# A change to a kernel

A Trainium2 kernel in Tile. Each change is traced through the code before it is run; then its result is given, and at the end why.

## The inputs

From the reference program:

~~~python
D_MODEL = 1024
BATCH = 1
SEQ = 256
DEPTH = 2
CTX_LEN = 256
GRID_W = 64
HEAD_DIM = 64
GROUP_WIDTH = D_MODEL // 4
QB = 128
ROPE_THETA = 10000.0
EPS = 1e-6
NEG = -1e30
F32 = jnp.float32
A_HEADS = GROUP_WIDTH // HEAD_DIM
A_QK = HEAD_DIM // 2
A_V = HEAD_DIM
B_HEADS = GROUP_WIDTH // HEAD_DIM
B_KV_HEADS = B_HEADS // 2
C_HEADS = GROUP_WIDTH // HEAD_DIM
C_Q_RANK = (3 * D_MODEL) // 16
C_KV_RANK = D_MODEL // 8
C_NOPE = HEAD_DIM
C_ROPE = HEAD_DIM // 2
C_V = HEAD_DIM
D_HEADS = GROUP_WIDTH // HEAD_DIM
D_KV_HEADS = D_HEADS // 2
WINDOW = 128
N_EXPERTS = 16
N_EXPERT_GROUPS = 4
EXPERTS_PER_GROUP = N_EXPERTS // N_EXPERT_GROUPS
TOP_K = 2
D_EXPERT = D_MODEL // 4
ALPHA = (2 * DEPTH) ** 0.25
BETA = (8 * DEPTH) ** -0.25
IN_COLS = sum(IN_SPLITS)
kernel_name = 'hybrid_parallel_head_groups_dit_moe'
~~~

The reference program's inputs, by name, type and shape:

~~~text
x: float32 [1, 256, 1024]
c: float32 [1, 1024]
ctx: float32 [1, 256, 1024]
c_ctx: float32 [1024]
w_ada: float32 [2, 1024, 6144]
b_ada: float32 [2, 6144]
w_in: float32 [2, 1024, 2144]
w_out: float32 [2, 1024, 1024]
diff_lambda_q1: float32 [2, 32]
diff_lambda_k1: float32 [2, 32]
diff_lambda_q2: float32 [2, 32]
diff_lambda_k2: float32 [2, 32]
diff_subln_g: float32 [2, 64]
gqa_q_norm_g: float32 [2, 64]
gqa_k_norm_g: float32 [2, 64]
mla_q_norm_g: float32 [2, 192]
mla_kv_norm_g: float32 [2, 128]
mla_w_uq: float32 [2, 192, 384]
mla_w_ukv: float32 [2, 128, 512]
swa_sink: float32 [2, 4]
ln1_g: float32 [2, 1024]
ln1_b: float32 [2, 1024]
ln2_g: float32 [2, 1024]
ln2_b: float32 [2, 1024]
router_w: float32 [1024, 16]
router_bias: float32 [16]
exp_w_gate: float32 [2, 16, 1024, 256]
exp_w_up: float32 [2, 16, 1024, 256]
exp_w_down: float32 [2, 16, 256, 1024]
~~~

## The kernel

This version passes the check below. Parts that the changes do not touch are left out, as marked.

~~~python
import math
from contextlib import ExitStack, contextmanager, nullcontext
import numpy as np
import concourse.bass as bass
import concourse.tile as tile
from concourse import mybir
from concourse.masks import make_identity
F32 = mybir.dt.float32
F32R = mybir.dt.float32r
BF16 = mybir.dt.bfloat16
I32 = mybir.dt.int32
AF = mybir.ActivationFunctionType
OP = mybir.AluOpType
AX = mybir.AxisListType
PSUM = bass.MemoryType.PSUM
DRAM = bass.MemoryType.DRAM
P = 128
D = 1024
KT = D // P
DEPTH = 2
SEQ = 256
CTX = 256
GRID_W = 64
THETA = 10000.0
EPS = 1e-6
ALPHA = (2 * DEPTH) ** 0.25
BIG = 1e30
NG = 4
EPG = 4
DE = 256
XW = D + EPG
CTX_TILES, LAT_TILES = (0, 1), (2, 3)
A_SC, B_SC, C_SC, D_SC = 32 ** -0.5, 64 ** -0.5, 96 ** -0.5, 64 ** -0.5
def _rope_table(rot):
    n = rot // 4
    inv = np.float32(THETA) ** (-np.arange(n, dtype=np.float32) / np.float32(n))
    t = np.arange(SEQ)
    ar = (t // GRID_W).astype(np.float32)[:, None] * inv
    ac = (t % GRID_W).astype(np.float32)[:, None] * inv
    cos = np.concatenate([np.cos(ar), np.cos(ar), np.cos(ac), np.cos(ac)], 1)
    sin = np.concatenate([np.sin(ar), np.sin(ac)], 1)
    both = np.concatenate([cos, -sin, sin], 1).astype(np.float32)
    return both.reshape(2, P, 2 * rot).transpose(1, 0, 2)
def shape_constants():
    rope = np.concatenate([_rope_table(32), _rope_table(64)], 2)
    k = np.arange(P)
    w0 = np.where(k[None, :] <= k[:, None], 0.0, -BIG)
    w1 = np.where(k[None, :] >= k[:, None], 0.0, -BIG)
    win = np.stack([w0, w1], 1).astype(np.float32)
    rows = np.zeros((P, 8), np.float32)
    for j in range(4):
        rows[32 * j:32 * j + 32, j] = A_SC
    for j in range(2):
        rows[64 * j:64 * j + 64, 4 + j] = B_SC
    blk = np.zeros((P, P), np.float32)
    blk[:64, :64] = 1.0 / 64
    blk[64:, 64:] = 1.0 / 64
    before = (k[:, None] < k[None, :]).astype(np.float32)
    small = np.zeros((P, 64), np.float32)
    small[:, 0:4] = 4 - np.arange(4)
    small[:, 4:8] = np.arange(4)
# ... lines 62 to 68 stand in the diff
        "k_iota": k[None, :].astype(np.float32),
# ... lines 70 to 75 stand in the diff
class Rows:
    def __init__(self, n, x, s, cols):
        self.n, self.x, self.s, self.cols = n, x, s, cols
class Net:
    def __init__(self, ctx, tc, I, out, dbg=None):
        self.tc, self.nc, self.I, self.out = tc, tc.nc, I, out
        self.dbg = dbg or {}
        pool = lambda name, bufs, **k: ctx.enter_context(tc.tile_pool(name=name, bufs=bufs, **k))
        self.cp = pool("const", 1)
        self.small = pool("small", 4)
        self.up = pool("u", 11)
        self.rp = pool("raw", 4)
        self.hp = pool("h", 8)
        self.pp = pool("p", 6)
        self.pj = pool("pj", 3)
        self.ps = pool("ps", 1, space=PSUM)
        self.dr = pool("dr", 1, space=DRAM)
        self.flip = 0
        self.hold = None
        self.scatters = []
    def u(self, shape, dt, name):
        return self.up.tile(shape, dt, name=name, tag="u")
    def h(self, shape, name, dt=F32):
        return self.hp.tile(shape, dt, name=name, tag="h")
    def p(self, shape, name, dt=F32):
        return self.pp.tile(shape, dt, name=name, tag="p")
    def raw(self, shape, name):
        return self.rp.tile(shape, F32, name=name, tag="raw")
    def sm(self, shape, name, dt=F32, bufs=None):
        return self.small.tile(shape, dt, name=name, bufs=bufs)
    def pa(self, name):
        return self.ps.tile([P, 512], F32, name=name, tag="a", bufs=2)
    def pw(self, name):
        return self.ps.tile([P, 512], F32, name=name, tag="w", bufs=2)
    def pt(self, name):
        return self.ps.tile([P, 4, P], F32, name=name, tag="t", bufs=2)
    def po(self, name):
        return self.ps.tile([P, 512], F32, name=name, tag="o", bufs=2)
# ... lines 114 to 116 left out
    def copy(self, out, in_):
        self.flip ^= 1
        (self.nc.vector.tensor_copy if self.flip else self.nc.scalar.copy)(out, in_)
    def rstd(self, ss, n, scale, name):
        nc = self.nc
        v = self.sm([P, n], name + "v")
        nc.vector.tensor_scalar(v, ss, scale, EPS, op0=OP.mult, op1=OP.add)
        r = self.sm([P, n], name + "r")
        nc.gpsimd.tensor_tensor(r, v, self.mhalf[:, :n], OP.pow)
        return r
    def ln_rows(self, x):
        nc = self.nc
        st = self.sm([P, 2, 6], "bst")
        for h in range(2):
            nc.vector.bn_stats(st[:, h, :], x[:, h * 512:(h + 1) * 512])
        mv = self.sm([P, 2], "bmv")
# ... lines 133 to 137 left out
    def ln_sums(self, x, total):
        nc = self.nc
        m = self.sm([P, 2], "lnm")
        nc.vector.tensor_scalar(m[:, 0:1], total, -1.0 / D, None, op0=OP.mult)
        nc.vector.tensor_scalar(m[:, 1:2], total, 1.0 / D, None, op0=OP.mult)
        sq = self.pj.tile([P, D], BF16, name="lnsq", tag="pj")
        ss = self.sm([P, 1], "lnss")
        self.last_sq = nc.scalar.activation(sq, x, AF.Square, bias=m[:, 0:1], accum_out=ss)
        return m[:, 1:2], self.rstd(ss, 1, 1.0 / D, "ls")
# ... lines 147 to 156 left out
    def split(self, hi, lo, src, after=None):
        if after is not None:
            with self.tc.issue_after(after.ins):
                self.nc.scalar.copy(hi, src)
        else:
            self.nc.scalar.copy(hi, src)
        self.nc.vector.tensor_sub(lo, src, hi.bitcast(F32))
    def mm3(self, out, a, b, start, stop):
        mm = self.nc.tensor.matmul
        mm(out, a[0], b[0], start=start, stop=False)
        mm(out, a[0], b[1], start=False, stop=False)
        return mm(out, a[1], b[0], start=False, stop=stop)
    @contextmanager
    def ordered(self, last=None):
        cur, tc = self.nc.cur_bb, self.tc
        last = {} if last is None else last
        n0 = len(cur.bb.instructions)
        yield
        assert self.nc.cur_bb is cur
        held = {getattr(self.nc, e).engine for e in ("tensor", "vector", "scalar", "gpsimd")}
        free = {d.ins.name for d in self.scatters}
        for i in cur.bb.instructions[n0:]:
            if i.engine in held:
                if i.engine in last:
                    tc.add_manual_dep(i, last[i.engine], mybir.DependencyInfo(
# ... lines 182 to 184 left out
    def consts(self):
        nc, cp, I = self.nc, self.cp, self.I
        nc.scalar.preload_act_table_set("natural_log_exp_and_others")
        self.ident = cp.tile([P, P], F32, name="ident")
# ... lines 189 to 201 left out
        nc.scalar.activation(e, cin, AF.Exp, scale=-1.0)
# ... lines 203 to 212 left out
    def consts2(self):
        nc, cp, I = self.nc, self.cp, self.I
# ... lines 215 to 225 left out
        self.before = cp.tile([P, P], BF16, name="before")
# ... lines 227 to 236 left out
        self.Y = self.dr.tile([7 * P, D], F32, name="Y")
    def ada_load(self, l, i, ks, al=None):
        nc, I = self.nc, self.I
# ... lines 240 to 252 left out
    def ada_mm(self, acc, ts, ks, stop, row=None):
# ... lines 254 to 257 left out
    def ada_lead(self, l, h, mod):
        nc, I = self.nc, self.I
# ... lines 260 to 284 left out
        ps = self.pt("adat")
# ... lines 286 to 294 left out
    def ada_rest(self, l, i, acc, b):
        nc = self.nc
        row = b
# ... lines 298 to 311 left out
    def ada_split(self, l, i):
# ... lines 313 to 320 left out
        def ahead():
            for k in range(k0, KT):
                ts.extend(self.ada_load(l, i, [k], None if k == k0 else self.u))
# ... lines 324 to 327 left out
        def end():
# ... lines 329 to 334 left out
    def bc_ada(self, l, i, half, streams, al=None):
        t = self.u([P, 2, D], F32, "bc") if al is None else al([P, 2, D], "bc")
        for s in streams:
            self.bc_row(t[:, s:s + 1], l, s, i, half)
        return t
# ... lines 340 to 372 left out
    def unit_rows(self, out, x, mean, r):
        nc = self.nc
        nb = self.sm([P, 1], "nb")
        nc.vector.tensor_scalar(nb, mean, r, -1.0, op0=OP.mult, op1=OP.mult)
        nc.scalar.activation(out, x, AF.Identity, scale=r, bias=nb)
# ... lines 378 to 382 left out
    def next_xT(self, xT, xn, i, mod):
# ... lines 384 to 386 left out
        for h in range(2):
            ps = self.pt("xT")
            t = self.pj.tile([P, 4, P], F32, name="xm", tag="pj")
            for k in range(4):
                kk = 4 * h + k
                nc.tensor.transpose(ps[:, k, :], xn[:, kk * P:(kk + 1) * P], self.ident)
            for k in range(4):
                kk = 4 * h + k
# ... lines 395 to 402 left out
        held = [self.h([P, 4, 256], "xnT") for _ in range(2)]
# ... lines 404 to 410 left out
    def w_half(self, l, segs, h, wide=False):
        W = self.I["w_in"][l]
# ... lines 413 to 415 left out
        for c0, n in segs:
# ... lines 417 to 419 left out
            if self.hold:
                self.wait_for(d, self.hold)
        self.hold = None
        his, los = [], []
        if wide:
            hl = [self.u([P, 4, width], F32R, n) for n in ("whi", "wlo")]
# ... lines 426 to 435 left out
    def project(self, xT, W, tiles, width, post, alone=False):
# ... lines 437 to 536 left out
        pt = self.pt("kat")
# ... lines 538 to 540 left out
    def post_BDkv(self, i, ps):
# ... lines 542 to 547 left out
        nb = self.head_norm(sb, 2, self.gk)
# ... lines 549 to 555 left out
        pt = self.pt("kbt")
# ... lines 557 to 564 left out
        pt = self.pt("qpt")
# ... lines 566 to 579 left out
        pt = self.pt("qat")
# ... lines 581 to 610 left out
        pt = self.pt("cqt")
# ... lines 612 to 627 left out
        pt = self.pt("qct")
# ... lines 629 to 640 left out
        pt = self.pt("krt")
# ... lines 642 to 644 left out
    def post_krT(self, ps):
# ... lines 646 to 648 left out
        for i in CTX_TILES:
            pt = self.pt("krb")
            nc.tensor.transpose(pt[:, 0, :], kr[:, i * P:(i + 1) * P], self.ident)
            self.post_kr(i, pt[:, 0, 96:128])
    def post_ckv(self, ps):
        nc = self.nc
        t = self.pj.tile([P, 512], F32, name="ckv", tag="pj")
        nc.scalar.copy(t, ps)
        sq = self.pj.tile([P, 512], F32, name="ckvs", tag="pj")
        nc.scalar.activation(sq, ps, AF.Square)
        pm = self.pa("ckvm")
# ... lines 660 to 662 left out
        nc.scalar.activation(r, r, AF.Exp, scale=-0.5)
# ... lines 664 to 666 left out
        for h in range(4):
            pk = self.pa("pkn")
            nc.tensor.matmul(pk[0:64, :], wk[:, h, 0, :], n, start=True, stop=True)
            self.copy(self.kC[0:64, h, :], pk[0:64, :])
        for i in range(4):
            pv = self.pa("pvc")
            nc.tensor.matmul(pv[:, :256], n[:, i * P:(i + 1) * P], wk[:, :, 1, :], start=True, stop=True)
            self.copy(self.vC[:, i, :], pv[:, :256])
    def layer_params(self, l):
        nc, I, cp = self.nc, self.I, self.cp
        row = lambda n, w: I[n][l:l + 1, :].to_broadcast([P, w])
        col = lambda n, o, w: I[n][l, o:o + w].rearrange("(p o) -> p o", o=1)
        self.gq = cp.tile([P, 64], F32, name="gq")
        self.gk = cp.tile([P, 64], F32, name="gk")
        nc.scalar.dma_start(self.gq, row("gqa_q_norm_g", 64))
        nc.scalar.dma_start(self.gk, row("gqa_k_norm_g", 64))
        self.sink = cp.tile([P, 4], F32, name="sink")
        nc.scalar.dma_start(self.sink, row("swa_sink", 4))
        lam = cp.tile([P, 4, 32], F32, name="lamv")
        for j, n in enumerate(("q1", "k1", "q2", "k2")):
            nc.scalar.dma_start(lam[:, j, :], row("diff_lambda_" + n, 32))
        lp = self.sm([P, 2, 32], "lamp", bufs=1)
        nc.vector.tensor_mul(lp, lam[:, 0::2, :], lam[:, 1::2, :])
        ls = self.sm([P, 2], "lams")
        nc.vector.tensor_reduce(ls, lp, axis=AX.X, op=OP.add)
# ... lines 692 to 706 left out
        nc.scalar.dma_start(self.wuq[:, 0, :], I["mla_w_uq"][l, 0:P, :])
        nc.scalar.dma_start(self.wuq[0:64, 1, :], I["mla_w_uq"][l, P:192, :])
        nc.gpsimd.tensor_scalar_mul(self.wuq[:, 0, :], self.wuq[:, 0, :], gcq[:, 0:1])
        nc.gpsimd.tensor_scalar_mul(self.wuq[0:64, 1, :], self.wuq[0:64, 1, :], gcq[0:64, 1:2])
        self.wukv = cp.tile([P, 512], F32, name="wukv")
        nc.scalar.dma_start(self.wukv, I["mla_w_ukv"][l])
    def front(self, l, xT, first, fill):
        every, qt = (0, 1, 2, 3), self.qt
        self.kv_tiles_A()
        if first:
            out = [(self.pa if n % 2 else self.pw)("pw") for n in range(4)]
            for h in range(2):
                w = first(h)
                for n, i in enumerate(every):
                    self.project_half(out[n], xT, w, i, 512, h)
# ... lines 722 to 728 stand in the diff
            W2 = self.w_chunk(l, [(0, 256), (768, 256)])
        self.project(xT, W2, qt, 512, self.post_AqBq, True)
        W = {}
        def load(n, segs):
            W[n] = self.w_chunk(l, segs)
        def units(n, tiles, width, post):
            return [f for i in tiles for f in self.project_units(xT, W[n], i, width, post, self.pw)]
        def mix(a, n):
            out, b = [], [fill.pop(0) for _ in range(min(n, len(fill)))]
            while a or b:
                if a and (not b or len(a) >= len(b)):
                    out.append(a.pop(0))
                else:
                    out.append(b.pop(0))
            return out
        load("BD", [(1024, 256), (1888, 256)])
        self.fill(fill, 5)
        self.kv_tiles_BD()
        work_A = mix(units("BD", every, 512, self.post_BDkv), 6) + \
            [lambda: load("q", [(1632, 256), (1280, 192), (1600, 32)])]
        work_B = lambda: mix(units("q", qt, 480, self.post_DqC), 6) + [lambda: load("c", [(1472, 160)])]
        pc, pr = [], []
        prep = self.route_prep(l)
        take = lambda n: [fill.pop(0) for _ in range(min(n, len(fill)))]
        wo = [lambda: self.load_w_out(l)]
        both = lambda *f: lambda: [g() for g in f]
        def work_D():
            kv = [lambda h=h: self.project_T(pc, xT, W["c"], 0, 0, 512, h) for h in range(2)]
            kv.append(lambda: self.post_ckv(pc[0]))
            if l == 0:
                return take(4)+kv+take(4)+wo
            kr = [lambda h=h: self.project_T(pr, xT, W["c"], 32, 0, 256, h) for h in range(2)]
            kr.append(lambda: self.post_krT(pr[0]))
# ... lines 762 to 772 left out
    def scores(self, q, k, i, window):
        nc = self.nc
        nk = 256 if i in CTX_TILES else 512
        s = self.pa("S")
        sl = self.qs(i)
        edge = window and i in LAT_TILES
# ... lines 779 to 783 left out
    def probs(self, t):
# ... lines 785 to 790 left out
        t.P = self.p([P, 2, 512], "P")
        t.nm = nm = self.sm([P, 2], "nm")
        S = []
        for j in range(2):
            s, nk = self.scores(*qk(j), i, kind == "D")
            S.append(s)
            nc.vector.tensor_reduce(nm[:, j:j + 1], s[:, :nk], axis=AX.X, op=OP.max, negate=True)
# ... lines 798 to 802 left out
        for j in range(2):
            self.last_exp = nc.scalar.activation(t.P[:, j, :nk], S[j][:, :nk], AF.Exp, bias=nm[:, j:j + 1],
                                                 accum_out=t.l[:, j:j + 1])
# ... lines 806 to 861 left out
            t = self.pj.tile([P, 512], F32, name="on", tag="pj")
# ... lines 863 to 878 left out
    def attend(self, l, phases):
        steps = []
        for kind, work, before in phases:
# ... lines 882 to 892 left out
        due, last, jobs = {}, {}, []
        at = lambda n, f, *a: due.setdefault(n, []).append(lambda: f(*a))
# ... lines 895 to 918 left out
    def residual(self, x, y, gate, out, mul=None, sums=False):
        nc = self.nc
        mul = mul or nc.vector.tensor_mul
        tot = self.sm([P, 4], "restot", bufs=8) if sums else None
        for h in range(2):
            s = slice(h * 512, (h + 1) * 512)
            t = self.pj.tile([P, 512], F32, name="rest", tag="pj")
            mul(t, y[h], gate[:, s])
            nc.vector.scalar_tensor_tensor(out[:, s], x[:, s], ALPHA, t, op0=OP.mult, op1=OP.add,
                                           **({"accum_out": tot[:, h:h + 1]} if sums else {}))
        if sums:
            nc.vector.tensor_tensor(tot[:, 2:3], tot[:, 0:1], tot[:, 1:2], OP.add)
            return tot, self.ln_sums(out, tot[:, 2:3])
    def load_w_out(self, l):
        self.W = W = [[None] * 2 for _ in range(2)]
        for n in range(2):
            for h in range(2):
# ... lines 936 to 938 left out
                if n == 0:
                    hl = [self.u([P, 4, 512], F32R, m) for m in ("wohi", "wolo")]
                    self.split_w(hl[0], hl[1], t, ON, lambda a: ONP)
                    W[n][h] = [[a[:, k, :] for a in hl] for k in range(4)]
                else:
                    W[n][h] = []
                    for q in range(2):
                        hl = [self.h([P, 2, 512], m, F32R) for m in ("wohi", "wolo")]
                        self.split_w(hl[0], hl[1], t[:, 2 * q:2 * q + 2, :], ON, lambda a: ONP)
                        W[n][h] += [[a[:, k, :] for a in hl] for k in range(2)]
    def out_proj(self, l, xs, tiles):
        nc, W = self.nc, self.W
        T = len(tiles)
        streams = (0, 1) if T == 4 else (0,)
# ... lines 953 to 960 left out
        self.ready = []
        self.route_start(T)
        if T == 4:
            ahead, run, rest = self.ada_late
            ahead()
        toks = [Rows(n, xs[i], 0 if i in LAT_TILES else 1, self.qs(i)) for n, i in enumerate(tiles)]
        end = toks[-1]
        with self.ordered():
# ... lines 969 to 1015 left out
            n0 = T - 2
# ... lines 1017 to 1030 left out
    def out_half(self, k, W, c, kinds="ABCD"):
# ... lines 1032 to 1038 left out
    def rows_residual(self, k, c):
# ... lines 1040 to 1045 left out
        self.nc.vector.scalar_tensor_tensor(k.x[:, s], k.x[:, s], ALPHA, t, op0=OP.mult, op1=OP.add,
                                            accum_out=k.tot[:, c:c + 1])
# ... lines 1048 to 1110 left out
    def route_prep(self, l):
        nc, I, T = self.nc, self.I, len(self.qt)
        streams = (0, 1) if T == 4 else (0,)
        S = len(streams)
        self.T = T
        kse = [P, S, KT, 16]
        rw = self.rw[:, None].to_broadcast(kse)
        mul = nc.gpsimd.tensor_mul
        at = {}
# ... lines 1120 to 1122 left out
        def begin():
            at["t"], at["n"] = self.cp.tile([P, 512], F32, name="rprep", tag="wukv" if T == 4 else "wuq"), 0
            at["rows"] = rows = self.pj.tile([48, P], F32, name="rvec", tag="pja", bufs=2)
# ... lines 1126 to 1132 left out
            nc.tensor.transpose(pt[:, 0, :nr], at["rows"][:nr, :], self.ident[:nr, :nr])
# ... lines 1134 to 1140 left out
        def sums(src):
            at["part"] = part = space(32).rearrange("p (s e) -> p s e", s=2)[:, :S]
            self.red(part, src.rearrange("p s k e -> p s e k"), OP.add)
# ... lines 1144 to 1168 left out
        self.th = self.ar(T, 16)
# ... lines 1170 to 1173 left out
        self.scatters, self.hx, self.slots = [], [], {}
        self.iota = self.ar(P)
        self.nc.scalar.dma_start(self.iota, self.I["k_iota"].to_broadcast([P, P]))
    def ar(self, *shape):
        n = int(np.prod(shape))
        ap = self.arena[:, self.taken:self.taken + n]
        self.taken += n
        assert self.taken <= 2048
        names = " ".join("abc"[:len(shape)])
        return ap if len(shape) == 1 else ap.rearrange(f"p ({names}) -> p {names}", **dict(zip("abc", shape)))
    def red(self, o, a, op):
        self.nc.vector.tensor_reduce(o, a, axis=AX.X, op=op)
# ... lines 1186 to 1190 left out
        self.last_tanh = nc.scalar.activation(self.th[:, k.n, :], k.z, AF.Tanh, scale=0.5)
# ... lines 1192 to 1195 left out
    def route_choose(self, n0):
        nc, kc, ar = self.nc, self.kc, self.ar
        tt, ts, red = nc.vector.tensor_tensor, nc.vector.tensor_scalar, self.red
        two = slice(n0, n0 + 2)
        th, og = self.th[:, two, :], self.ogb[:, two, :]
# ... lines 1201 to 1203 left out
        (gt, eq), mask, own, gj, den = self.wide, ar(8, 4), ar(2, 4, 4), ar(2, 4), ar(2)
# ... lines 1205 to 1220 left out
        first = [lambda: None, lambda: None, lambda: None,
# ... lines 1222 to 1231 left out
    def route_weights(self, n0):
        nc = self.nc
        tt, ts, red = nc.vector.tensor_tensor, nc.vector.tensor_scalar, self.red
        og, gt, sg, mask, own, gj, den = self.pick
        put = lambda q: ts(self.hx[n0 + q][:, D:XW], gj[:, q, :], den[:, q:q + 1], 0.5, op0=OP.mult, op1=OP.mult)
        return [lambda: red(mask, gt, OP.add),
                lambda: ts(mask, mask, float(2), None, op0=OP.is_lt),
# ... lines 1239 to 1244 left out
    def route_count(self, n0):
        nc = self.nc
        self.pc = pc = self.pa("pcnt")
        for q in range(2):
            o = pc[:, 4 * q:4 * q + 4]
            nc.tensor.matmul(o, self.before, self.ogb[:, n0 + q, :], start=True, stop=(n0 + q == 0))
            for e in range(n0 + q):
                nc.tensor.matmul(o, self.ones_b, self.ogb[:, e, :], start=False, stop=(e == n0 + q - 1))
    def route_slot(self, n0):
        nc, kc, ar = self.nc, self.kc, self.ar
        tt = nc.vector.tensor_tensor
        two, pc = slice(n0, n0 + 2), self.pc
        val, slot, pick = self.val[:, two, :], ar(2), ar(2, 4)
        self.slots[n0] = slot
        return [lambda: tt(val, pc[:, 0:8].rearrange("p (t g) -> p t g", t=2), kc[:, None, 24:28].to_broadcast([P, 2, 4]), OP.add),
                lambda: tt(pick, val, self.ogb[:, two, :], OP.mult),
                lambda: self.red(slot, pick, OP.add),
                lambda: nc.vector.tensor_copy(self.xslot[:, two], slot)]
    def route_send(self, n0):
        for q in range(2):
            d = self.nc.gpsimd.indirect_dma_start(
                out=self.X[:, :], out_offset=bass.IndirectOffsetOnAxis(ap=self.xslot[:, n0 + q:n0 + q + 1], axis=0),
                in_=self.hx[n0 + q], in_offset=None)
            for e in self.scatters:
                self.tc.declare_no_dep(d.ins, e.ins, reason="each token has a row of its own")
            self.scatters.append(d)
    @staticmethod
    def weave(*lists):
        lists = [list(x) for x in lists]
        while any(lists):
            for x in lists:
                if x:
                    x.pop(0)()
    def route_sum(self):
        self.ptot = self.pa("ptot")
        for n in range(self.T):
            self.nc.tensor.matmul(self.ptot[:, 0:4], self.ones_b, self.ogb[:, n, :], start=(n == 0), stop=(n == self.T - 1))
    def route_rank(self):
        nc, kc, T, ar = self.nc, self.kc, self.T, self.ar
        tt, stt, ts = nc.vector.tensor_tensor, nc.vector.scalar_tensor_tensor, nc.vector.tensor_scalar
        desc, iota4 = kc[:, 0:4], kc[:, 4:8]
        self.tot = tot = ar(4)
        nc.vector.tensor_copy(tot, self.ptot[:, 0:4])
        self.metai = self.small.tile([P, 16], I32, name="metai", bufs=1)
        if T < 4:
            return
        key, self.rank, self.R, t16, gid = ar(4), ar(4), ar(4, 4), ar(4, 4), ar(4)
        stt(key, tot, 4.0, desc, op0=OP.mult, op1=OP.add)
        tt(t16, key[:, None, :].to_broadcast([P, 4, 4]), key[:, :, None].to_broadcast([P, 4, 4]), OP.is_gt)
        self.red(self.rank, t16, OP.add)
        tt(self.R, self.rank[:, None, :].to_broadcast([P, 4, 4]), iota4[:, :, None].to_broadcast([P, 4, 4]), OP.is_equal)
        tt(t16, self.R, iota4[:, None, :].to_broadcast([P, 4, 4]), OP.mult)
        self.red(gid, t16, OP.add)
        ts(self.metai[:, 4:8], gid, 512.0, None, op0=OP.mult)
        nc.vector.tensor_copy(self.metai[:, 0:4], gid)
    def route_slots(self):
        nc, kc, T, ar = self.nc, self.kc, self.T, self.ar
# ... lines 1302 to 1308 stand in the diff
            self.red(base, t16, OP.add)
            ts(cap, self.rank, 0.0, float(P), op0=OP.is_equal, op1=OP.mult)
            nc.vector.tensor_scalar_add(cap, cap, float(P))
        else:
            nc.vector.tensor_copy(base, kc[:, 32:36])
            nc.vector.memset(cap, float(P))
        over = ar(4)
        tt(over, tot, cap, OP.subtract)
        ts(nx, over, 0.0, None, op0=OP.is_gt)
        stt(nx, over, float(P), nx, op0=OP.is_gt, op1=OP.add)
        tt(t16, nx[:, None, :].to_broadcast([P, 4, 4]), low, OP.mult)
# ... lines 1320 to 1326 stand in the diff
        tt(pre, self.val, bT(kc[:, 24:28]), OP.subtract)
        tt(val, pre, bT(cap), OP.is_lt)
        tt(val, val, bT(dlt), OP.mult)
        tt(val, val, bT(xbase), OP.add)
        tt(val, val, pre, OP.add)
        tt(val, val, self.ogb, OP.mult)
# ... lines 1333 to 1338 stand in the diff
            tt(x1, xb, nx, OP.add)
            ts(x1, x1, float(x), None, op0=OP.is_gt)
            stt(x1, xb, float(x), x1, op0=OP.is_le, op1=OP.mult)
            stt(row, xb, -float(P), cap, op0=OP.mult, op1=OP.add)
            stt(row, row, float(x * P), kc[:, 24:28], op0=OP.add, op1=OP.add)
# ... lines 1344 to 1361 stand in the diff
        nc = self.nc
        oh = [self.ar(P) for _ in range(2)]
        for n in range(2):
            self.picked = nc.vector.tensor_scalar(oh[n], self.iota, self.slots[0][:, n:n + 1], None, op0=OP.is_equal)
        hl = self.u([P, 2, KT, P], F32R, "xbhl")
        hi, lo = hl[:, 0], hl[:, 1]
        for q in range(2):
            pt = self.pt("xbp")
            for k in range(4):
                for n in range(2):
                    nc.tensor.matmul(pt[:, k, :], self.hx[n][:, (4 * q + k) * P:(4 * q + k + 1) * P], oh[n],
                                     start=(n == 0), stop=(n == 1))
            self.split(hi[:, 4 * q:4 * q + 4, :], lo[:, 4 * q:4 * q + 4, :], pt)
        pg = self.pa("gtp")
        for n in range(2):
            nc.tensor.matmul(pg[:, :4], oh[n], self.hx[n][:, D:XW], start=(n == 0), stop=(n == 1))
        gt = self.sm([P, 4], "gt", bufs=8)
        nc.vector.tensor_copy(gt, pg[:, :4])
        return hi, lo, gt
    def weight(self, t, w, e, *idx):
        self.nc.sync.dma_start(t, w[(e, *idx)] if isinstance(e, int) else
                               w[(bass.ds(e, 1), *idx)].rearrange("o p t n -> (o p) t n"))
    def split2(self, hi, lo, src, cut, after):
        with self.tc.issue_after(after.ins) if after else nullcontext():
            self.nc.scalar.copy(hi, src)
        n = src.shape[1]
        for eng, a, b in ((self.nc.vector, 0, cut), (self.nc.gpsimd, cut, n)):
            if b > a:
                eng.tensor_sub(lo[:, a:b], src[:, a:b], hi[:, a:b].bitcast(F32))
    def quarter(self, t, name, cut, after):
# ... lines 1392 to 1414 stand in the diff
                between()
        t = self.raw([P, 2, D], "edn")
        self.weight(t, I["exp_w_down"][l].rearrange("e (t p) n -> e p t n", p=P), e)
        t = t.rearrange("p f (c n) -> p (f c) n", c=2)
        down = lambda after: self.quarter(t[:, 0:2], "edn", 2, after) + self.quarter(t[:, 2:4], "edn", 1, after)
        return W, down if late else down(after)
    def weights_in(self, l, e, h, after):
        t = self.raw([P, 4, 512], "egu")
        for c, n in enumerate(("exp_w_gate", "exp_w_up")):
            self.weight(t[:, :, 256 * c:256 * c + 256], self.I[n][l].rearrange("e (h t p) n -> e h p t n", p=P, t=4), e, h)
# ... lines 1425 to 1472 stand in the diff
            base = [load(4 + r, 12 * P, engines=[ET.Activation if r else ET.SP]) for r in range(NG)]
            xrows = [[b, b + P] if r == 0 else [b] for r, b in enumerate(base)]
# ... lines 1475 to 1522 stand in the diff
            if mod is None:
                nc.sync.dma_start(self.out[0, (i - 2) * P:(i - 1) * P, :], xs[i])
            else:
                if i in LAT_TILES:
                    nc.sync.dma_start(self.xd[i - 2], xs[i])
                got[n] = self.next_norm(xs[i], tot[:, 3:4])
# ... lines 1529 to 1535 stand in the diff
            for k, f in enumerate(stages):
                if 0 <= t - k < len(tiles):
                    f(t - k, tiles[t - k])
    def wait_for(self, a, b):
        self.tc.add_manual_dep(a.ins, b.ins.name, mybir.DependencyInfo(
            mybir.DependencyClass.Sync, mybir.DependencyReason.DATA), reason="keeps the queue free for the rows")
    def load_x(self, tiles, after=None):
        xs = {}
        with self.tc.issue_after(after.ins) if after else nullcontext():
            for i in tiles:
                xs[i] = self.p([P, D], "x")
                if self.l:
                    src = self.xd[i - 2]
                else:
                    src = self.I["ctx" if i < 2 else "x"][0, (i % 2) * P:(i % 2 + 1) * P, :]
                self.nc.scalar.dma_start(xs[i], src)
        return xs
    def run(self):
# ... lines 1554 to 1557 left out
        xs = self.load_x((0, 1, 2, 3))
# ... lines 1559 to 1561 left out
        held = {1: self.hold_xT(xs, CTX_TILES), 0: self.hold_xT(xs, LAT_TILES)}
# ... lines 1563 to 1565 left out
        def first(h):
# ... lines 1567 to 1574 left out
        for l in range(DEPTH):
            last = l == DEPTH - 1
            tiles = LAT_TILES if last else (0, 1, 2, 3)
            self.qt, self.q0 = tiles, tiles[0]
            self.nq = len(tiles) * P
            self.groups = (LAT_TILES,) if last else (CTX_TILES, LAT_TILES)
# ... lines 1581 to 1588 left out
                fill = [self.zero_fill] + self.ada_units(0, 1) + self.ada_units(0, 2) + \
                    self.ada_lead(1, 0, mods[1]) + self.ada_lead(1, 1, mods[1]) + self.ada_units(1, 1)
                more, *self.ada_late = self.ada_split(1, 2)
                fill += more
            self.front(l, xT, None if l else first, fill)
            with self.tc.issue_after(self.last_exp.ins):
                nc.scalar.preload_act_table_set("exp_and_others")
            xs = self.load_x(tiles, self.last_exp)
            self.out_proj(l, xs, tiles)
            xT = self.moe(l, xs, tiles, None if last else mods[l + 1])
    def zero_fill(self):
        nc = self.nc
        z = self.raw([P, XW], "zero")
# ... lines 1602 to 1608 stand in the diff
          "mla_kv_norm_g", "mla_w_uq", "mla_w_ukv", "swa_sink", "ln1_g", "ln1_b", "ln2_g", "ln2_b", "router_w",
          "router_bias", "exp_w_gate", "exp_w_up", "exp_w_down"]
def body(tc, I, out, dbg=None):
    with ExitStack() as ctx:
        Net(ctx, tc, I, out, dbg).run()
def kernel(**inputs):
    import concourse.bacc as _bacc
    from concourse.bass_utils import run_bass_kernel_spmd as _run
    nc = _bacc.Bacc("TRN2", target_bir_lowering=False, num_devices=1)
    arrays = {f"in_{n}_dram": np.ascontiguousarray(inputs[n]) for n in INPUTS}
    arrays.update({f"in_{n}_dram": a for n, a in shape_constants().items()})
    I = {k[3:-5]: nc.dram_tensor(k, a.shape, mybir.dt.from_np(a.dtype), kind="ExternalInput").ap()
         for k, a in arrays.items()}
    out = nc.dram_tensor("out_0_dram", (1, SEQ, D), F32, kind="ExternalOutput").ap()
    with tile.TileContext(nc) as tc:
        body(tc, I, out)
    r = _run(nc, [arrays], core_ids=[0])
    return r.results[0]["out_0_dram"]
~~~

## The check

Each version is built for the chip and then run in the instruction-level simulator with its race detector on. The run must end, and the outputs must be finite and agree with the reference within bounds. A version can fail by a data race, a semaphore race, a deadlock, NaN or inf, wrong values, a read of memory that it has not written, or a refusal by the build. The simulator fills memory that was never written with NaN and refuses most reads of bytes that still belong to an earlier tile. Tile gives a tile its slot at its first write; tiles of one tag take their slots in the order in which the code first writes them, while other ready work may be reordered; a deadlock over slots is found when the kernel is built.

## Change 1, to the kernel above

~~~diff
--- before.py
+++ after.py
@@ -62,7 +62,7 @@
     g = np.arange(4)
     small[:, 8:24] = (g[None, :] < g[:, None]).astype(np.float32).reshape(-1)
     small[:, 24:28] = 512 * g
-    small[:, 32:36] = 128 * g
+    small[:, 32:36] = np.array([0, 128, 256, 512])
     small[:, 28:32] = np.array([0, 256, 384, 512])
     return {
         "k_rope": np.ascontiguousarray(rope.reshape(P, -1)),
@@ -70,6 +70,11 @@
         "k_mat": np.ascontiguousarray(np.concatenate([blk, rows, small, win.reshape(P, -1), before], 1)),
     }
 IN, INP, ON, ONP = 2,0,1,1
+LAST = 4 * P
+RARE = 2, 1
+GATHER = {1: (0, 1), 2: (2, 3)}
+PICK = {1: (0, 1, 2, 3)}
+MID = {2: (0, 1), 3: (2, 3)}
 class Bag:
     def __init__(self, **k):
         self.__dict__.update(k)
@@ -722,7 +727,6 @@
             for n, i in enumerate(every):
                 self.post_AkAv(i, out[n])
         else:
-            self.hold = self.last_gather
             W2 = self.w_chunk(l, [(0, 256), (768, 256)])
             self.project(xT, self.W1, every, 512, self.post_AkAv, True)
         if first:
@@ -1302,7 +1306,6 @@
         tt, stt, ts = nc.vector.tensor_tensor, nc.vector.scalar_tensor_tensor, nc.vector.tensor_scalar
         iota4, tot = kc[:, 4:8], self.tot
         low = kc[:, 8:24].rearrange("p (a b) -> p a b", a=4)
-        nb = 5 if T == 4 else 4
         base, cap, nx, xb, t16 = ar(4), ar(4), ar(4), ar(4), ar(4, 4)
         if T == 4:
             tt(t16, self.R.rearrange("p r g -> p g r"), kc[:, None, 28:32].to_broadcast([P, 4, 4]), OP.mult)
@@ -1320,7 +1323,7 @@
         self.red(xb, t16, OP.add)
         xbase, dlt = ar(4), ar(4)
         stt(xbase, xb, float(P), cap, op0=OP.mult, op1=OP.subtract)
-        nc.vector.tensor_scalar_add(xbase, xbase, float(nb * P))
+        nc.vector.tensor_scalar_add(xbase, xbase, float(LAST + P))
         tt(dlt, base, xbase, OP.subtract)
         bT = lambda a: a[:, None, :].to_broadcast([P, T, 4])
         val, pre, slot = ar(T, 4), ar(T, 4), ar(T)
@@ -1333,6 +1336,7 @@
         self.red(slot, val, OP.add)
         self.yslot = self.small.tile([P, 4], I32, name="yslot", bufs=1)
         nc.vector.tensor_copy(self.yslot[:, :T], slot)
+        self.yrow = slot
         x1, row, m5 = ar(4), ar(4), ar(5)
         self.red(m5[:, 0:1], nx, OP.add)
         for x in range(2):
@@ -1344,18 +1348,15 @@
             stt(row, row, 1.0, x1, op0=OP.mult, op1=OP.mult, accum_out=m5[:, 3 + x:4 + x])
             stt(x1, x1, 1.0, iota4, op0=OP.mult, op1=OP.mult, accum_out=m5[:, 1 + x:2 + x])
         nc.vector.tensor_copy(self.metai[:, 8:13], m5)
-    def block_in(self, row0, al, eng=None):
-        nc = self.nc
-        xb = al([P, XW], "xb")
+    def block_in(self, row0, xb, hl, gt, eng=None):
+        nc = self.nc
         (eng or nc.scalar).dma_start(xb, self.X[row0:row0 + P, :] if isinstance(row0, int) else self.X[bass.ds(row0, P), :])
-        hl = self.u([P, 2, KT, P], F32R, "xbhl")
         hi, lo = hl[:, 0], hl[:, 1]
         for q in range(2):
             pt = self.pt("xbp")
             for k in range(4):
                 nc.tensor.transpose(pt[:, k, :], xb[:, (4 * q + k) * P:(4 * q + k + 1) * P], self.ident)
             self.split(hi[:, 4 * q:4 * q + 4, :], lo[:, 4 * q:4 * q + 4, :], pt)
-        gt = self.sm([P, 4], "gt", bufs=8)
         nc.gpsimd.tensor_copy(gt, xb[:, D:XW])
         return hi, lo, gt
     def block_pick(self):
@@ -1392,23 +1393,10 @@
         hl = [self.h([P, 2, 512], name + m, F32R) for m in "hl"]
         self.split2(hl[0], hl[1], t, cut, after)
         return [[a[:, k, :] for a in hl] for k in range(2)]
-    def blocks_in(self, xrows, rare=False, eng=None):
-        return [self.block_in(r, self.h if rare else self.p, eng) for r in xrows]
-    def expert_weights(self, l, e, after=None, rare=False, between=None, late=False):
+    def blocks_in(self, xrows, eng=None):
+        return [self.block_in(r, self.p([P, XW], "xb"), self.u([P, 2, KT, P], F32R, "xbhl"), self.sm([P, 4], "gt", bufs=8), eng) for r in xrows]
+    def expert_weights(self, l, e, after=None, between=None, late=False):
         I, W, Wd = self.I, [], []
-        if rare:
-            gu = [x[l].rearrange("e (h t p) n -> e h p t n", p=P, t=2) for x in (I["exp_w_gate"], I["exp_w_up"])]
-            for h in range(4):
-                t = self.h([P, 2, 512], "egu")
-                for c in range(2):
-                    self.weight(t[:, :, 256 * c:256 * c + 256], gu[c], e, h)
-                W += self.quarter(t, "egu", 2, None)
-            dn = I["exp_w_down"][l].rearrange("e (t p) (c n) -> e t p c n", p=P, c=2)
-            for f in range(2):
-                t = self.h([P, 2, 512], "edn")
-                self.weight(t, dn, e, f)
-                Wd += self.quarter(t, "edn", 2, None)
-            return W, Wd
         for h in range(2):
             W += self.weights_in(l, e, h, after)
             if h == 0 and between:
@@ -1425,48 +1413,97 @@
         hl = [self.u([P, 4, 512], F32R, m) for m in ("eguh", "egul")]
         self.split2(hl[0], hl[1], t, 3, after)
         return [[a[:, k, :] for a in hl] for k in range(4)]
-    def experts(self, l, grp, blocks, yrows, after=None, rare=False, ahead=None, ready=()):
-        nc = self.nc
-        al = self.h if rare else self.p
-        ys = [[self.po("y0"), self.po("y1")] if b == 0 else [self.pw("y2"), self.pw("y3")] for b in range(len(yrows))]
-        for j in range(EPG):
-            W, Wd = ready.pop(0) if ready else self.expert_weights(l, grp * EPG + j, after if j < 2 else None, rare)
-            if j == 2 and ahead:
-                ahead()
-            for b, (hi, lo, gt) in enumerate(blocks):
-                ps = self.pa("pgu")
-                for h in range(2):
-                    for k in range(4):
-                        kk = 4 * h + k
-                        self.mm3(ps, (hi[:, kk, :], lo[:, kk, :]), W[kk], kk == 0, kk == KT - 1)
-                th = self.pj.tile([P, 256], F32, name="th", tag="pja", bufs=2)
-                self.tanh_x = nc.scalar.activation(th, ps[:, 0:256], AF.Tanh, scale=0.5)
-                ac = self.pj.tile([P, 256], F32, name="ac", tag="pjb", bufs=2)
-                nc.vector.scalar_tensor_tensor(ac, th, 1.0, ps[:, 0:256], op0=OP.add, op1=OP.mult)
-                nc.vector.scalar_tensor_tensor(ac, ac, gt[:, j:j + 1], ps[:, 256:512], op0=OP.mult, op1=OP.mult)
-                pt = self.pt("acp")
-                for f in range(2):
-                    nc.tensor.transpose(pt[:, f, :], ac[:, f * P:(f + 1) * P], self.ident)
-                ah = self.pj.tile([P, 2, P], F32R, name="ah", tag="pjd", bufs=2)
-                alo = self.pj.tile([P, 2, P], F32R, name="alo", tag="pjl", bufs=1)
-                self.split(ah, alo, pt[:, 0:2, :])
-                for n in range(2):
-                    for f in range(2):
-                        self.mm3(ys[b][n], (ah[:, f, :], alo[:, f, :]),
-                                 Wd[2 * f + n],
-                                 j == 0 and f == 0, j == EPG - 1 and f == 1)
-        for b, r in enumerate(yrows):
-            yo = al([P, D], "yo")
+    def gate_up(self, W, block, ps):
+        hi, lo, gt = block
+        W = iter(W)
+        for kk in range(KT):
+            self.mm3(ps, (hi[:, kk, :], lo[:, kk, :]), next(W), kk == 0, kk == KT - 1)
+        return ps
+    def rare_weights(self, l, e, t, hl):
+        I = self.I
+        gu = [x[l].rearrange("e (h t p) n -> e h p t n", p=P, t=2) for x in (I["exp_w_gate"], I["exp_w_up"])]
+        dn = I["exp_w_down"][l].rearrange("e (t p) (c n) -> e t p c n", p=P, c=2)
+        def gate_up():
+            for h in range(4):
+                for c in range(2):
+                    self.weight(t[:, :, 256 * c:256 * c + 256], gu[c], e, h)
+                self.split(*hl, t)
+                yield from ([a[:, k, :] for a in hl] for k in range(2))
+        def down():
+            for f in range(2):
+                self.weight(t, dn, e, f)
+                self.split(*hl, t)
+                yield from ([a[:, k, :] for a in hl] for k in range(2))
+        return gate_up(), down()
+    def down(self, ps, Wd, gt, j, ys, first, last):
+        nc = self.nc
+        th = self.pj.tile([P, 256], F32, name="th", tag="pja", bufs=2)
+        nc.scalar.activation(th, ps[:, 0:256], AF.Tanh, scale=0.5)
+        ac = self.pj.tile([P, 256], F32, name="ac", tag="pjb", bufs=2)
+        nc.vector.scalar_tensor_tensor(ac, th, 1.0, ps[:, 0:256], op0=OP.add, op1=OP.mult)
+        nc.vector.scalar_tensor_tensor(ac, ac, gt[:, j:j + 1], ps[:, 256:512], op0=OP.mult, op1=OP.mult)
+        pt = self.pt("acp")
+        for f in range(2):
+            nc.tensor.transpose(pt[:, f, :], ac[:, f * P:(f + 1) * P], self.ident)
+        ah = self.pj.tile([P, 2, P], F32R, name="ah", tag="pjd", bufs=2)
+        alo = self.pj.tile([P, 2, P], F32R, name="alo", tag="pjl", bufs=1)
+        self.split(ah, alo, pt[:, 0:2, :])
+        Wd = iter(Wd)
+        for f in range(2):
             for n in range(2):
-                self.copy(yo[:, n * 512:(n + 1) * 512], ys[b][n])
-            nc.scalar.dma_start(self.Y[r:r + P, :], yo)
+                self.mm3(ys[n], (ah[:, f, :], alo[:, f, :]), next(Wd), first and f == 0, last and f == 1)
+    def rows_out(self, ys, row, yo):
+        for n in range(2):
+            self.copy(yo[:, n * 512:(n + 1) * 512], ys[n])
+        self.nc.scalar.dma_start(self.Y[row:row + P, :], yo[:, :D])
+    def overflow(self, l, T):
+        nc = self.nc
+        load = self.meta
+        nx = load(8, 3)
+        with self.tc.If(nx > 0):
+            xb = self.h([P, XW], "rxb")
+            t = self.h([P, 2, 512], "rt")
+            hl = [self.h([P, 2, 512], "rhl", F32R) for _ in range(2)]
+            xt = self.u([P, 2, KT, P], F32R, "xbhl")
+            gt = self.sm([P, 4], "gt", bufs=8)
+            ys = [self.pw("y0"), self.pw("y1")]
+            ps = self.pa("pgu")
+            for x in range(2 if T == 4 else 1):
+                g = load(9 + x, 3, engines=[mybir.EngineType.SP])
+                xr = load(11 + x, 16 * P - P, engines=[mybir.EngineType.Activation])
+                block = self.block_in(xr, xb, xt, gt)
+                for j in range(EPG):
+                    W, Wd = self.rare_weights(l, g * EPG + j, t, hl)
+                    self.down(self.gate_up(W, block, ps), Wd, gt, j, ys, j == 0, j == EPG - 1)
+                self.rows_out(ys, LAST + P + x * P, xb)
+    def meta(self, c, hi, **k):
+        return self.nc.values_load(self.metai[0:1, c:c + 1], min_val=0, max_val=hi,
+                                   skip_runtime_bounds_check_because="worked out on the chip", **k)
+    def last_rows(self, n0):
+        nc = self.nc
+        oh = self.pj.tile([P, P], F32, name="lastoh", tag="pjd", bufs=2)
+        nc.vector.tensor_scalar(oh, self.iota, float(LAST), self.yrow[:, n0:n0 + 1], op0=OP.add, op1=OP.is_equal)
+        pt = self.pt("lastp")
+        nc.tensor.transpose(pt[:, 0, :], oh, self.ident)
+        nc.scalar.copy(self.pickT[:, n0, :], pt[:, 0, :])
+    def y_rows(self, n):
+        yg = self.p([P, D], "yg")
+        self.nc.gpsimd.indirect_dma_start(
+            out=yg, out_offset=None, in_=self.Y[:, :],
+            in_offset=bass.IndirectOffsetOnAxis(ap=self.yslot[:, n:n + 1], axis=0))
+        return yg
+    def combine(self, x, n, y, tot):
+        nc = self.nc
+        for c in range(2):
+            ps = (self.pw if c else self.pa)("pcomb")
+            nc.tensor.matmul(ps, self.pickT[:, n, :], y[c], start=True, stop=True)
+            nc.vector.scalar_tensor_tensor(x[:, c * 512:(c + 1) * 512], ps, 1.0, x[:, c * 512:(c + 1) * 512],
+                                           op0=OP.mult, op1=OP.add, accum_out=tot[:, c:c + 1])
+        nc.vector.tensor_tensor(tot[:, 2:3], tot[:, 0:1], tot[:, 1:2], OP.add)
     def moe(self, l, xs, tiles, mod):
-        nc, tc = self.nc, self.tc
-        T = len(tiles)
+        nc, T = self.nc, len(tiles)
         ET = mybir.EngineType
-        load = lambda c, hi, **k: nc.values_load(self.metai[0:1, c:c + 1], min_val=0, max_val=hi,
-                                                 skip_runtime_bounds_check_because="worked out on the chip", **k)
-        top = 16 * P - P
+        load = self.meta
         streams = (0, 1) if T == 4 else (0,)
         if T == 4:
             grp = [load(r, 3, engines=[ET.SP]) for r in range(NG)]
@@ -1475,48 +1512,76 @@
         else:
             grp = range(NG)
             xrows = [[4 * P * g] for g in grp]
-        row = 0
-        blocks = []
-        enter = lambda: blocks.append(self.blocks_in(xrows[0], eng=nc.sync if T == 4 else None))
+        first = [0]
+        for x in xrows:
+            first.append(first[-1] + P * len(x))
+        after = self.last_tanh
+        blocks = {}
         if T == 4:
+            enter = lambda: blocks.update({0: self.blocks_in(xrows[0], eng=nc.sync)})
             self.ready.append(self.expert_weights(l, grp[0] * EPG, between=enter))
         else:
-            blocks.append([self.block_pick()])
+            blocks[0] = [self.block_pick()]
             W, dn = self.ready[0]
             self.ready[0] = W, dn(self.picked)
+            after = self.picked
+        ys = {}
+        end = NG - 1
+        def finish(t):
+            r, j, b = t.r, t.j, t.b
+            if j == 0:
+                ys[r, b] = [self.po("y0"), self.po("y1")] if b == 0 else [self.pw("y2"), self.pw("y3")]
+            self.down(t.ps, t.Wd, blocks[r][b][2], j, ys[r, b], j == 0, j == EPG - 1)
+            if j == EPG - 1 and r != end:
+                self.rows_out(ys[r, b], first[r] + P * b, self.p([P, D], "yo"))
+        prev, g2 = None, None
         for r in range(NG):
-            ahead = (lambda: blocks.append(self.blocks_in(xrows[r + 1]))) if r < NG - 1 else None
-            rows = [row + P * c for c in range(len(xrows[r]))]
-            self.experts(l, grp[r], blocks[r], rows, self.last_tanh if T == 4 else self.picked, ahead=ahead, ready=self.ready)
-            row = rows[-1] + P
-            if r == 0:
-                self.route_slots()
-        g2 = self.bc_ada(l, 2, 1, streams)
+            for j in range(EPG):
+                W, Wd = self.ready.pop(0) if self.ready else self.expert_weights(l, grp[r] * EPG + j, after if r == 0 and j < 2 else None)
+                if j == 2 and r != end:
+                    blocks[r + 1] = self.blocks_in(xrows[r + 1])
+                for b in range(len(xrows[r])):
+                    t = Bag(r=r, j=j, b=b, Wd=Wd, ps=self.gate_up(W, blocks[r][b], self.pa("pgu")))
+                    if prev:
+                        finish(prev)
+                    prev = t
+                if r == 1 and j == 0:
+                    self.route_slots()
+                    self.pickT = self.ar(T, P)
+                if (r, j) == RARE:
+                    W, Wd = self.expert_weights(l, grp[r] * EPG + j + 1, late=True)
+                    self.overflow(l, T)
+                    self.ready.append((W, Wd(None)))
+                if r == end and j == 0:
+                    g2 = self.bc_ada(l, 2, 1, streams)
+                    ygs = {}
+                if r == end:
+                    for n in GATHER.get(j, ()):
+                        if n < T:
+                            ygs[n] = self.y_rows(n)
+                    for n in PICK.get(j, ()):
+                        if n < T:
+                            self.last_rows(n)
+                    for n in MID.get(j, ()):
+                        if n < T:
+                            i = tiles[n]
+                            nc.gpsimd.tensor_mul(ygs[n], ygs[n], g2[:, 0 if i in LAT_TILES else 1, :])
+                            nc.vector.scalar_tensor_tensor(xs[i], xs[i], ALPHA, ygs[n], op0=OP.mult, op1=OP.add)
+        finish(prev)
         ln = self.bc_pair("ln2_g", "ln2_b", l)
         if mod is not None:
             self.W1 = self.w_chunk(l + 1, [(256, 512)], True)
-        nx = load(8, 3)
-        with tc.If(nx > 0):
-            for x in range(2 if T == 4 else 1):
-                g = load(9 + x, 3, engines=[ET.SP])
-                xr = load(11 + x, top, engines=[ET.Activation])
-                self.experts(l, g, self.blocks_in([xr], True), [row], rare=True)
-                row += P
-        def mul(out, a, b):
-            self.flip ^= 1
-            (nc.vector if self.flip else nc.gpsimd).tensor_mul(out, a, b)
         xT = None if mod is None else self.alloc_xT()
-        ygs = []
-        for n, i in enumerate(tiles):
-            yg = self.h([P, D], "yg")
-            self.last_gather = nc.gpsimd.indirect_dma_start(
-                out=yg, out_offset=None, in_=self.Y[:, :],
-                in_offset=bass.IndirectOffsetOnAxis(ap=self.yslot[:, n:n + 1], axis=0))
-            ygs.append(yg)
         got = {}
-        def res(n, i):
-            got[n] = self.residual(xs[i], [ygs[n][:, 0:512], ygs[n][:, 512:1024]],
-                                   g2[:, 0 if i in LAT_TILES else 1, :], xs[i], mul, True)
+        def sums(n, i):
+            if n % 2 == 0:
+                s = 0 if i in LAT_TILES else 1
+                self.yg = [self.pj.tile([P, 512], F32, name="ylast", tag="pj") for _ in range(2)]
+                for c in range(2):
+                    nc.vector.tensor_mul(self.yg[c], ys[end, 0][c], g2[:, s, c * 512:(c + 1) * 512])
+            tot = self.sm([P, 4], "restot", bufs=8)
+            self.combine(xs[i], n, self.yg, tot)
+            got[n] = tot, self.ln_sums(xs[i], tot[:, 2:3])
         def aff(n, i):
             tot, (mean, r) = got[n]
             self.affine(xs[i], xs[i], xs[i], mean, r, ln[:, 0, :], ln[:, 1, :], tot[:, 3:4])
@@ -1529,7 +1594,7 @@
         def tra(n, i):
             if mod is not None:
                 self.next_xT(xT, got[n], i, mod)
-        self.skew((res, aff, tra), tiles)
+        self.skew((sums, aff, tra), tiles)
         return xT
     def skew(self, stages, tiles):
         for t in range(len(tiles) + len(stages) - 1):
@@ -1602,7 +1667,7 @@
         nc.gpsimd.memset(z, 0.0)
         for b in range(16):
             nc.gpsimd.dma_start(self.X[b * P:(b + 1) * P, :], z)
-        for b in (5, 6):
+        for b in (4, 5, 6):
             nc.gpsimd.dma_start(self.Y[b * P:(b + 1) * P, :], z[:, :D])
 INPUTS = ["x", "c", "ctx", "c_ctx", "w_ada", "b_ada", "w_in", "w_out", "diff_lambda_q1", "diff_lambda_k1",
           "diff_lambda_q2", "diff_lambda_k2", "diff_subln_g", "gqa_q_norm_g", "gqa_k_norm_g", "mla_q_norm_g",
~~~

### Trace

1. The diff, hunk by hunk.
- `small[:, 32:36]`: Y bases for T=2 become 0, 128, 256, 512.
- New constants LAST=512, RARE, GATHER, PICK, MID.
- `front`: the `self.hold` assignment goes.
- `route_slots`: `nb` goes, overflow base is 640, and `self.yrow = slot` is kept.
- `block_in` and `blocks_in` take their tiles from the caller (tags p, u, small).
- `expert_weights` loses `rare`.
- `experts` becomes `gate_up`, `down`, `rows_out`, `rare_weights` and `overflow` (tags h, u, w, a).
- New `last_rows` (pjd, t, arena), `y_rows` (p) and `combine` (a, w).
- `moe`: one-step pipeline, with group 3's result left in PSUM tag o.
- `zero_fill`: Y block 4 is zeroed too.

2. Do Y rows agree? At T=4, `first` is 0, 256, 384, 512, and the rank bases `[0, 256, 384, 512]` match. At T=2, `first` is 0, 128, 256, 384, with bases 0, 128, 256, 512. Group 3 is never stored, because `rows_out` needs `r != end`. Its tokens gather rows 512 to 639. Those hold zeros from `for b in (4, 5, 6)`, and neither layer writes them: r=0..2 reach row 511 at most, and overflow starts at LAST+P=640. Two overflow blocks end at 896 = 7*P, the size of Y. The removed `nb` has no printed reader left.

3. Is the last group's pick right? `oh[token, s]` is 1 where s+512 equals `yrow`. Transposed, `pickT[s, token]` is the stationary operand, so the matmul yields `sum_s oh[token, s] * y[s]`. An overflow token has yrow >= 640 and groups 0 to 2 have yrow < 512, so both get zero. Could a zero multiply a NaN? Unused rows of the block come from X, which `zero_fill` writes in full, and in layer 1 they hold finite older rows. The products stay finite.

4. The sum. MID gives `ALPHA*x + yg*g2`, and `combine` adds the picked `ys*g2`. For T=4, n=0,1 are context (s=1) and n=2,3 latent (s=0). `self.yg` is rebuilt at n=0 and n=2. At T=2 it is built once with s=0. Each token takes its value from exactly one source. `accum_out` comes from the final write of x, so `tot[:, 2:3]` is the full row sum.

5. Operand legality. `tensor_mul(self.yg[c], ys..., g2)` has one PSUM input, and so does the `combine` add with `ps`. The PSUM page of the Trainium skill allows VectorE one. The GpSimd multiply takes `ygs` and `g2`, both SBUF. `pickT` and `ylast` are both F32, as in `block_pick`, and 512 columns fit one bank. The `tensor_scalar` puts an immediate first and a [P,1] fp32 second. The skill's scalar-operand text allows either kind.

6. PSUM slots. Tag a has 2: at (r, j), `gate_up` fills one while `prev` holds the other, then `finish(prev)` frees it. At (2,1), `ps` of (2,1) is held and (2,0) is finished, so overflow's `pgu` fits. Its y0, y1 take tag w, free since group 0's second block was written out by `finish` of (0,3,1) at (1,0). Tag o holds ys[2,0] across the If, and nothing inside the If writes it. Tag o then holds ys[3,0] until the multiplies at n=2, while `combine` uses a and w. The open accumulation in o keeps its own banks, so no `start=True` elsewhere clears it.

7. Tag h, 8 slots. Each Wd takes 4. While `gate_up` of j runs, Wd(j-1) and Wd(j) are live: 8. At RARE (2,1), Wd(2,0) is done and Wd(2,1) holds 4. With `late=True`, Wd(2,2) stays in a raw tile. Overflow takes rxb, rt and two rhl: 4, giving 8. `Wd(None)` comes after the If and reuses those. It is exactly full, with no cycle.

8. Tag u, 11 slots. At overflow: gate/up of (2,2) 4, at most 4 of (2,1), xbhl(2), overflow's xbhl and the arena: 11. In group 3: g2, xbhl, the arena and two experts make 11. `alloc_xT` and `bc_pair` are left out; they follow the last `gate_up`, and overflow's tile is no longer among them.

9. Tag p, 6 slots. At T=4, xs hold 4, and yg0, yg1 at j=1 fill it. At j=2, `y_rows(2)` stands in the code before the MID work on yg0. Does that lock? The MID multiply and add are not first writes of p tiles and depend only on gather 0, g2 and xs. No `ordered()` encloses them, so as ready work they may go ahead and release the slot. Then yg2, yg3 get slots. Earlier, xb(3) and yo(2) need only the two free ones, in turn.

10. Tag pj, 3 slots. `ylast` holds 2 from n=0 to combine(1), leaving one for lnsq. At t=2 new ones are written after combine(1); aff(1) and tra(0) then share the third slot. `xm` needs one at a time. The body of `affine` is left out, so whether it needs two together is not visible.

11. The overflow generators. `gate_up()` loads h=0..3 into `t`, splits into `hl` and yields k=0,1: eight items for kk=0..7, row (2h+k)*128, right. `down()` yields (f,c) in the order that `for f`, `for n` takes them. The refills of `t` and `hl` are later writes of the same tiles, which Tile orders after their readers. `xb` is reused as output after the transposes and the `gt` copy, and Tile orders that too.

12. Order of new reads. `route_slots` runs at (1,0), before `load(8, 3)` at (2,1), before `y_rows` and before `last_rows` at (3,1). Stores of group 2 come in `finish` of (2,3), called at (3,0), before the gathers at (3,1). The gather reads all of `self.Y`, so earlier stores on the scalar queue are tracked. The new gathers are not among the `declare_no_dep` pairs.

13. The arena limit is 2048 columns. `pickT` adds 512 at T=4 and 256 at T=2. Printed users at T=4: iota 128, th 64, each choice pair about 75, the rank and slot work under 200. That leaves wide room, though some allocations are left out.

14. Removed names: `tanh_x` and `last_gather`. The printed reader of `last_gather` goes with it, and the printed code never reads `tanh_x`. Left-out lines cannot be judged. The only printed `rare=` and `experts` callers were rewritten. Dropping `hold` removes only a queue-pacing wait.

15. Weighing. Numbering, zero rows, pick orientation, slots and operands agree. The riskiest new access is the gather of Y block 4 for last-group tokens, closed by `for b in (4, 5, 6)` with `r != end`. The tightest place is tag p at (3,2), closed by the free reordering of MID. The remainder lies in unseen lines (`affine`, `tanh_x`). The forecast is that it passes.

Verdict before the run: it passes the check (chance of passing: 82 in 100).

### Result

The version passed the check.

## Why change 1 passed

A near version deadlocked:

~~~text
DeadlockException: Deadlock detected!
Tile xb_4965 (needed by I-4958, BassTileConditionalBlock from kernel.py::1465) is waiting for a slot of tag 'h' of pool 'h' (bufs=8); only 4 of that tag's slots are held (by ednh_4889, ednh_4893, ednl_4890, ednl_4894), but this control-flow block can't start until as many are free as its body uses.
If the tiles on a line above must be live at the same time, raise bufs= for their tag or give some of them another tag.
  line 1688, in kernel: with tile.TileContext(nc) as tc:
~~~

From that version to this one (the hunks that bear on the fault; 7 others are left out):

~~~diff
--- before.py
+++ after.py
@@ -72,5 +72,8 @@
 IN, INP, ON, ONP = 2,0,1,1
 LAST = 4 * P
-MID = {1: (0, 1), 2: (2, 3)}
+RARE = 2, 1
+GATHER = {1: (0, 1), 2: (2, 3)}
+PICK = {1: (0, 1, 2, 3)}
+MID = {2: (0, 1), 3: (2, 3)}
 class Bag:
     def __init__(self, **k):
@@ -1346,9 +1349,7 @@
             stt(x1, x1, 1.0, iota4, op0=OP.mult, op1=OP.mult, accum_out=m5[:, 1 + x:2 + x])
         nc.vector.tensor_copy(self.metai[:, 8:13], m5)
-    def block_in(self, row0, al, eng=None):
-        nc = self.nc
-        xb = al([P, XW], "xb")
+    def block_in(self, row0, xb, hl, gt, eng=None):
+        nc = self.nc
         (eng or nc.scalar).dma_start(xb, self.X[row0:row0 + P, :] if isinstance(row0, int) else self.X[bass.ds(row0, P), :])
-        hl = self.u([P, 2, KT, P], F32R, "xbhl")
         hi, lo = hl[:, 0], hl[:, 1]
         for q in range(2):
@@ -1414,26 +1414,25 @@
         self.split2(hl[0], hl[1], t, 3, after)
         return [[a[:, k, :] for a in hl] for k in range(4)]
-    def gate_up(self, W, block, al):
+    def gate_up(self, W, block, ps):
         hi, lo, gt = block
-        ps = al("pgu")
         W = iter(W)
         for kk in range(KT):
             self.mm3(ps, (hi[:, kk, :], lo[:, kk, :]), next(W), kk == 0, kk == KT - 1)
         return ps
-    def rare_weights(self, l, e):
+    def rare_weights(self, l, e, t, hl):
         I = self.I
+        gu = [x[l].rearrange("e (h t p) n -> e h p t n", p=P, t=2) for x in (I["exp_w_gate"], I["exp_w_up"])]
+        dn = I["exp_w_down"][l].rearrange("e (t p) (c n) -> e t p c n", p=P, c=2)
         def gate_up():
-            gu = [x[l].rearrange("e (h t p) n -> e h p t n", p=P, t=2) for x in (I["exp_w_gate"], I["exp_w_up"])]
             for h in range(4):
-                t = self.h([P, 2, 512], "egu")
                 for c in range(2):
                     self.weight(t[:, :, 256 * c:256 * c + 256], gu[c], e, h)
-                yield from self.quarter(t, "egu", 2, None)
+                self.split(*hl, t)
+                yield from ([a[:, k, :] for a in hl] for k in range(2))
         def down():
-            dn = I["exp_w_down"][l].rearrange("e (t p) (c n) -> e t p c n", p=P, c=2)
             for f in range(2):
-                t = self.h([P, 2, 512], "edn")
                 self.weight(t, dn, e, f)
-                yield from self.quarter(t, "edn", 2, None)
+                self.split(*hl, t)
+                yield from ([a[:, k, :] for a in hl] for k in range(2))
         return gate_up(), down()
     def down(self, ps, Wd, gt, j, ys, first, last):
@@ -1454,23 +1453,28 @@
             for n in range(2):
                 self.mm3(ys[n], (ah[:, f, :], alo[:, f, :]), next(Wd), first and f == 0, last and f == 1)
-    def rows_out(self, ys, row, al):
-        yo = al([P, D], "yo")
+    def rows_out(self, ys, row, yo):
         for n in range(2):
             self.copy(yo[:, n * 512:(n + 1) * 512], ys[n])
-        self.nc.scalar.dma_start(self.Y[row:row + P, :], yo)
-    def overflow(self, l, row, T):
+        self.nc.scalar.dma_start(self.Y[row:row + P, :], yo[:, :D])
+    def overflow(self, l, T):
         nc = self.nc
         load = self.meta
         nx = load(8, 3)
         with self.tc.If(nx > 0):
+            xb = self.h([P, XW], "rxb")
+            t = self.h([P, 2, 512], "rt")
+            hl = [self.h([P, 2, 512], "rhl", F32R) for _ in range(2)]
+            xt = self.u([P, 2, KT, P], F32R, "xbhl")
+            gt = self.sm([P, 4], "gt", bufs=8)
+            ys = [self.pw("y0"), self.pw("y1")]
+            ps = self.pa("pgu")
             for x in range(2 if T == 4 else 1):
                 g = load(9 + x, 3, engines=[mybir.EngineType.SP])
                 xr = load(11 + x, 16 * P - P, engines=[mybir.EngineType.Activation])
-                hi, lo, gt = self.block_in(xr, self.h)
-                ys = [self.po("y0"), self.po("y1")]
+                block = self.block_in(xr, xb, xt, gt)
                 for j in range(EPG):
-                    W, Wd = self.rare_weights(l, g * EPG + j)
-                    self.down(self.gate_up(W, (hi, lo, gt), self.pw), Wd, gt, j, ys, j == 0, j == EPG - 1)
-                self.rows_out(ys, row + x * P, self.h)
+                    W, Wd = self.rare_weights(l, g * EPG + j, t, hl)
+                    self.down(self.gate_up(W, block, ps), Wd, gt, j, ys, j == 0, j == EPG - 1)
+                self.rows_out(ys, LAST + P + x * P, xb)
     def meta(self, c, hi, **k):
         return self.nc.values_load(self.metai[0:1, c:c + 1], min_val=0, max_val=hi,
@@ -1559,17 +1549,21 @@
                     self.route_slots()
                     self.pickT = self.ar(T, P)
+                if (r, j) == RARE:
+                    W, Wd = self.expert_weights(l, grp[r] * EPG + j + 1, late=True)
+                    self.overflow(l, T)
+                    self.ready.append((W, Wd(None)))
                 if r == end and j == 0:
-                    self.overflow(l, LAST + P, T)
                     g2 = self.bc_ada(l, 2, 1, streams)
-                    ygs = [self.y_rows(n) for n in range(2)]
-                if r == end and j == 1:
-                    for n, i in enumerate(tiles):
-                        self.last_rows(n)
-                if r == end and j in MID:
-                    for n in MID[j]:
+                    ygs = {}
+                if r == end:
+                    for n in GATHER.get(j, ()):
+                        if n < T:
+                            ygs[n] = self.y_rows(n)
+                    for n in PICK.get(j, ()):
+                        if n < T:
+                            self.last_rows(n)
+                    for n in MID.get(j, ()):
                         if n < T:
                             i = tiles[n]
-                            if n == 2:
-                                ygs += [self.y_rows(n) for n in range(2, T)]
                             nc.gpsimd.tensor_mul(ygs[n], ygs[n], g2[:, 0 if i in LAT_TILES else 1, :])
                             nc.vector.scalar_tensor_tensor(xs[i], xs[i], ALPHA, ygs[n], op0=OP.mult, op1=OP.add)
~~~

The tightest place is tag `h` at `with tc.If(nx > 0):`, with eight slots. At `RARE = 2, 1` the pending `prev` still needs its down weights: two `quarter` calls with two tiles each hold four slots. The body now writes `rxb`, `rt` and two `rhl`, four tiles reused for every quarter, expert and overflow block, so four held and four needed make eight. `expert_weights(..., late=True)` leaves the next expert's down weights in a raw tile, and `Wd(None)` splits them into `h` only after the If.

The rule comes from the message: the control-flow block "can't start until as many are free as its body uses". The near version called `self.overflow(l, LAST + P, T)` at group 3, `j == 0`, also before the pending `finish`. The message shows four slots held by `ednh` and `ednl` tiles, likely expert 0 of that group. Its body wrote `xb`, a fresh `egu` or `edn` with two more tiles per quarter, and `yo`: more than the four free slots. The tiles' `finish` came after the block in the code, and it first writes tiles of tags that the body writes too (`th`, `ac`, `acp`), so it could not go ahead of the block; the build found a deadlock and gave no program. Which edit alone would have sufficed is not run. The new body's PSUM also fits: `y0`, `y1` take tag `w`, and `pgu` takes the slot of `a` that `prev` leaves.

On a chip. No chip run of this version is shown, and a pass in the simulator leaves that open.

The trace in hindsight. The forecast was right. Step 7 decided it: four slots for Wd(2,1), four for the overflow body, and Wd(2,2) kept in a raw tile. It counted the body's tiles together, which is what the block rule asks, without stating that rule. One detail is false: step 1 says that `blocks_in` takes its tiles from the caller, but only `block_in` does, and `blocks_in` makes them itself with `self.p`, `self.u` and `self.sm`. No later step rests on it. Step 15 ranked Y block 4 and tag `p` above tag `h`, where the near version broke. The pass settles the reordering assumed in step 9, and the doubts about `affine` and `tanh_x`. Those two, and the arena total of step 13, rested on left-out lines. Whether the input made the overflow branch run is not shown.

To carry over. When a Tile conditional block is placed inside a software pipeline, look for tags with slots held by other tiles whose last use comes after the block and cannot be scheduled ahead of it; for each such tag, add the slots its whole body uses to those held: the sum must fit `bufs`.
